# A change to a kernel

A Trainium2 kernel in raw Bass. Each change is traced through the code before it is run; then its result is given, and at the end why.

## The inputs

From the reference program:

~~~python
D_MODEL = 2048
BATCH = 1
SEQ = 1024
DEPTH = 1
D_MIX = D_MODEL
D_HGRN = D_MIX // 2
D_GLA = D_MIX - D_HGRN
HGRN_DK = 128
HGRN_HEADS = D_HGRN // HGRN_DK
HGRN_DV = D_HGRN // HGRN_HEADS
GLA_HEADS = 4
GLA_DK_TOTAL = D_GLA // 2
GLA_DK = GLA_DK_TOTAL // GLA_HEADS
GLA_DV = D_GLA // GLA_HEADS
GLA_GATE_RANK = 16
GLA_GATE_TAU = 16.0
PLE_DIM = 256
CHUNK = 64
EPS = 1e-6
IN_SPLITS = [D_HGRN, D_HGRN, D_HGRN, D_HGRN,
             GLA_DK_TOTAL, GLA_DK_TOTAL, D_GLA, D_GLA,
             GLA_GATE_RANK]
D_IN = sum(IN_SPLITS)
kernel_name = "hgrn2_gla_parallel_heads_ple"
_drawn_inputs = setup_inputs
def setup_inputs(seed: int = 0) -> dict:
    key = jax.random.key(seed)
    ks = jax.random.split(key, 16)
    f32 = jnp.float32
    nrm = lambda k, shape, s: (jax.random.normal(k, shape, f32) * s)
    gain = lambda k, shape: 1.0 + 0.02 * jax.random.normal(k, shape, f32)
    return {
        "x": jax.random.normal(ks[0], (BATCH, SEQ, D_MODEL), f32),
        "p": jax.random.normal(ks[1], (DEPTH, BATCH, SEQ, PLE_DIM), f32),
        "norm_mix_w": gain(ks[2], (DEPTH, D_MODEL)),
        "w_in": nrm(ks[3], (DEPTH, D_MODEL, D_IN), D_MODEL ** -0.5),
        "hgrn_lb": nrm(ks[4], (DEPTH + 1, D_HGRN), 0.1),
        "gla_gate_w2": nrm(ks[5], (DEPTH, GLA_GATE_RANK, GLA_DK_TOTAL), GLA_GATE_RANK ** -0.5),
        "gla_gate_b": nrm(ks[6], (DEPTH, GLA_DK_TOTAL), 0.01),
        "hgrn_norm_w": gain(ks[7], (DEPTH, D_HGRN)),
        "gla_norm_w": gain(ks[8], (DEPTH, D_GLA)),
        "w_out": nrm(ks[9], (DEPTH, D_MIX, D_MODEL), D_MIX ** -0.5),
        "ple_proj": nrm(ks[10], (DEPTH, PLE_DIM, D_MODEL), PLE_DIM ** -0.5),
        "ple_norm_w": gain(ks[11], (DEPTH, D_MODEL)),
        "ple_gate_norm_w": gain(ks[12], (DEPTH, D_MODEL)),
        "ple_gate_w": nrm(ks[13], (DEPTH, D_MODEL, D_MODEL), D_MODEL ** -0.5),
        "ple_gate_b": nrm(ks[14], (DEPTH, D_MODEL), 0.01),
        "final_norm_w": gain(ks[15], (D_MODEL,)),
    }
def setup_inputs(seed=0):
    import zlib
    import numpy as np
    out = dict(_drawn_inputs(seed))
    spreads = {}
    factors = {'norm_mix_w': 3.28,
     'hgrn_lb': 8.0,
     'gla_gate_b': 30.002,
     'hgrn_norm_w': 86.989,
     'gla_norm_w': 91.462,
     'ple_norm_w': 200.0,
     'ple_gate_norm_w': 64.0,
     'ple_gate_b': 200.0,
     'final_norm_w': 20.712}
    for name, (base, spread) in spreads.items():
        noise = np.random.default_rng([zlib.crc32(name.encode()), seed]).standard_normal(out[name].shape)
        drawn = base * np.exp(spread * noise) if base else spread * noise
        out[name] = __import__('jax').numpy.asarray(drawn.astype(out[name].dtype))
    for name, factor in factors.items():
        out[name] = (out[name] * factor).astype(out[name].dtype)
    return out
~~~

## The kernel

This version passes the check below. Parts that the changes do not touch are left out, as marked.

~~~python
from contextlib import ExitStack
import numpy as np
import concourse.bass as bass
from concourse import mybir
F32 = mybir.dt.float32
F32R = mybir.dt.float32r
U8 = mybir.dt.uint8
ALU = mybir.AluOpType
ACT = mybir.ActivationFunctionType
AX = mybir.AxisListType
P = 128
SEQ, D = 1024, 2048
KT = D // P
HALVES = 2
TH = SEQ // HALVES
C = 128
NC_ = TH // C
LEVELS = 7
NH, NG = 8, 4
HEADS = NH + NG
PLE = 256
RANK = 16
# ... lines 23 to 29 left out
I_SLABS = NH * SLABS_H + NG * SLABS_G
E_SLABS, E_TILES = 2, HALVES * KT
OUT_SLABS = 28
GATE_SLABS = OUT_SLABS
# ... lines 34 to 37 left out
S_OUT = E_SLABS + HALVES * I_SLABS
S_GATE = S_OUT + OUT_SLABS
HK = KT // 2
P1, P2, P5, P6, P7, P4, P3 = range(7)
def out_slab(n):
    return n // 4, n % 4
# ... lines 44 to 59 stand in the diff
def part_done(n, j=1):
    return tile_done(t_of(S_OUT)) + 2 * n + j
def gate_done(n, j=1):
    return part_done(OUT_SLABS + n, j)
# ... lines 64 to 66 left out
    return tile_done(t_of(g))
def act_place(a, k):
# ... lines 69 to 75 stand in the diff
def tile_done(t):
    return t + 3
def tile_free(pair):
    return pair + 2
def slab_columns():
# ... lines 81 to 85 left out
    cols = []
# ... lines 87 to 94 left out
class Steps:
    def __init__(self, eng, sem, spacer):
        self.eng, self.sem, self.n, self.spacer = eng, sem, 0, spacer
    def mark(self, ins):
        ins.then_inc(self.sem, 1)
        self.n += 1
    def wait(self):
        if self.n:
            self.eng.wait_ge(self.sem, self.n)
    def space(self):
        self.wait()
        self.mark(self.spacer())
    def fresh(self):
        self.space()
        if self.n:
# ... lines 110 to 116 stand in the diff
        def sem(name):
            return ctx.enter_context(nc.semaphore(name))
        act_hi = sb("act_hi", [P, KT, TH], F32R)
        act_lo = sb("act_lo", [P, KT, TH], F32R)
        feat = sb("feat", [P, KT, TH])
# ... lines 122 to 124 left out
        work = sb("work", [P, 22, TH])
        def unit(i, n=1):
            v = work[:, i:i + n, :]
            return v.rearrange("p n t -> p (n t)")
# ... lines 129 to 131 left out
        r_e0 = sb("r_e", [P, TH])
        glr_r, glr_t0 = sb("glr_r", [P, TH], F32R), sb("glr_t", [P, TH])
# ... lines 134 to 139 left out
        ident = sb("ident", [P, P])
# ... lines 141 to 177 left out
        g_sum = h_sum
        e_sum = [state_g[:, TH:2 * TH], x_lv2[:, :]]
# ... lines 180 to 198 stand in the diff
        head_vec = vecs[:, 32:32 + 3 * HEADS]
        g_vec = vecs[:, 32 + 3 * HEADS:32 + 3 * HEADS + 3 * KT]
# ... lines 201 to 217 left out
        PART = TH // 2
        z_g, z_m, z_1, z_2 = glr_t, x_lv2[:, :], state_g[:, TH:2 * TH], r_e0[:, :]
        z_ps = [acc[1][:, 0:PART], ms_ps[:, 0:PART]]
# ... lines 221 to 223 left out
        def tokens(part):
            return slice(part * PART, (part + 1) * PART)
# ... lines 226 to 228 left out
        ROWS_X, ROWS_E, ROWS_H, ROWS_F = (1, 2), (3, 4), (5, 6), (7, 8)
# ... lines 230 to 239 left out
        act_hi_ready, act_lo_ready = sem("act_hi_ready"), sem("act_lo_ready")
# ... lines 241 to 249 left out
        acc_ready = sem("acc_ready")
        acc_free = [sem("acc_free0"), sem("acc_free1")]
        sp_ready, ls_ready, sig_ready = sem("sp_ready"), sem("ls_ready"), sem("sig_ready")
# ... lines 253 to 268 left out
        p_loaded = [sem("p_loaded0"), sem("p_loaded1")]
        p_hi, p_lo = sem("p_hi"), sem("p_lo")
# ... lines 271 to 282 stand in the diff
        h_sq, h_added = sem("h_sq"), sem("h_added")
        g2_sq, g2_sum, g2_ready = sem("g2_sq"), sem("g2_sum"), sem("g2_ready")
        f_scaled, out_stored = sem("f_scaled"), sem("out_stored")
# ... lines 286 to 289 left out
        z_sum, z_sq, z_var, z_y0 = sem("z_sum"), sem("z_sq"), sem("z_var"), sem("z_y0")
# ... lines 291 to 297 left out
        for k in range(HK):
            FILLS_AT[(5, 5, 5, 5, 6, 6, 7, 7)[k]].append((10, k))
            for a in (11, 12, 13, 14):
                FILLS_AT[4 * (a - 9) + k // 2].append((a, k))
# ... lines 302 to 310 stand in the diff
        out_banks = [acc[0], acc[1], tr_ps, ms_ps]
        out_free = [acc_free[0], acc_free[1], sem("tr_free"), sem("ms_free")]
# ... lines 313 to 320 left out
        def gate_place(n, j):
            return n % 2 * 2 + j
        def gate_turn(n):
            base = 10 if gate_place(n, 0) else OUT_PAIR + WIDE + 10
# ... lines 325 to 335 stand in the diff
            return (0, 1, 4, 5, 6, 7, 0, 1)[k] if a == 10 else k % T_BUFS
        def fill_src(a, k):
# ... lines 338 to 341 left out
            if a == 2:
                return feat[:, (k + HK) % KT, :]
            return feat[:, k, :]
        def fill_scale(a, k):
            if a == 4:
                return 1.0 if k < HK else -1.0
            return nmix[:, k:k + 1] if a < 2 else None
        def tile_kept(q):
            return h_out[q % 4], q // 4 * 32 + 16
        def tile_stored(q):
            return h_out[q % 4], q // 4 * 32 + 32
        def t_turn(a, k):
            if a == 10:
                return k // 6
            return (a - 11) * 2 + k // T_BUFS + (2 if t_place(a, k) < 2 else 0)
# ... lines 357 to 359 left out
        def _(sp):
            W_OUT = E_SLABS + I_SLABS
            def load_slab(g, half=0):
                at = []
                if not isinstance(g, int):
                    at = [slabs[bass.ds(g - half * I_SLABS, 1), j, :, :].rearrange("o p n -> (o p) n") for j in range(2)]
                elif g >= S_OUT:
                    what, i = out_slab(g - S_OUT) if g < S_GATE else GATE_PARTS[g - S_GATE]
# ... lines 368 to 449 left out
            def load_x_tile(q):
# ... lines 451 to 453 left out
                sp.dma_start(xt_sb[q % 2], x_feat[h, c]).then_inc(xb_loaded[q % 2], 16)
            def load_e_again(j):
                if j >= len(e_back):
                    sp.wait_ge(e_added, j + 2 - len(e_back))
                sp.dma_start(e_back[j % len(e_back)], e_scratch[j]).then_inc(e_again[j % len(e_back)], 16)
            def keep_h(q):
                h, c, n, j = OUT_TILES[q]
                sp.wait_ge(out_free[out_place(n, j)], out_done(n))
                if q >= 4:
                    sp.wait_ge(*tile_stored(q - 4))
                sp.dma_start(h_kept[h, c], (feat, work)[h][:, c, :]).then_inc(h_out[q % 4], 16)
            def store_signed(q):
                h, c = OUT_TILES[q][0:2]
                sp.wait_ge(hs_ready, q + 1)
# ... lines 468 to 488 stand in the diff
            load_slab(S_OUT + 2)
            for n in range(OUT_SLABS):
# ... lines 491 to 500 left out
                if n == 7:
                    for u in range(len(e_buf)):
                        sp.wait_ge(e_stored[u], len(range(u, E_TILES, len(e_buf))) * 16)
                for j in E_AT.get(n + 1, ()):
                    load_e_again(j)
                for j in range(2):
# ... lines 507 to 530 stand in the diff
                if n + 3 < GATE_SLABS:
# ... lines 532 to 535 left out
            for part in range(2):
                for u, (n0, n1) in enumerate(((T0, T0 + 4), (T0 + 4, T1))):
                    sp.wait_ge(tok_scaled, part * NC_ + 2 * u + 2)
                    sp.dma_start(out[1, n0:n1, :, tokens(part)].rearrange("k p n -> p k n"), work[:, n0:n1, tokens(part)]
                                 ).then_inc(out_stored, 16)
                for u in range(0, KT - N_TOK, 2):
                    n = Z_ORDER[u]
                    sp.wait_ge(f_scaled, KT + part * (KT - N_TOK) + (u + 2))
                    sp.dma_start(out[1, n:n + 2, :, tokens(part)].rearrange("k p n -> p k n"), work[:, n:n + 2, tokens(part)]
                                 ).then_inc(out_stored, 16)
            sp.wait_ge(out_stored, (KT + 2 * (2 + (KT - N_TOK) // 2)) * 16)
        @block.gpsimd
        def _(pool):
            for s, credit in ((w_lo_ready, 2), (acc_ready, 2), (acc_free[0], 1), (acc_free[1], 1), (out_free[2], 1), (out_free[3], 1),
# ... lines 550 to 552 left out
            for k in range(0, KT, 2):
# ... lines 554 to 556 left out
                nc.gpsimd.tensor_tensor(x_sq[k % 8], feat[:, k, :], feat[:, k, :], ALU.mult).then_inc(x_even, 1)
# ... lines 558 to 673 left out
        def _(pe):
# ... lines 675 to 803 left out
            def row_sums(no, added, count, total):
                pe.wait_ge(added, count)
                nc.tensor.matmul(rows_ps[no][:, :], ones[:, :], total, start=True, stop=True).then_inc(rows_ready, 1)
# ... lines 807 to 875 left out
            out_hooks[26] = {2: lambda: row_sums(ROWS_H[0], h_added, 24, h_sum[0])}
            out_hooks[24] = {2: lambda: row_sums(ROWS_E[1], e_added, 2 * KT + 1, e_sum[1])}
            for n in range(OUT_SLABS):
# ... lines 879 to 886 stand in the diff
                        pe.wait_ge(out_free[at], gate_turn(n) + 1)
                    pe.wait_ge(w_hi_ready, g * 2 + (j + 1))
                    pe.wait_ge(w_lo_ready, g * 2 + (j + 3))
                    for part in (range(2) if (n, j) == (GATE_SLABS - 1, 1) else (None,)):
                        if part == 0:
                            pe.wait_ge(out_free[1], gate_freed(n - 1))
                        elif part == 1:
                            pe.wait_ge(out_free[at], gate_turn(n) + 1)
                        to, toks = (out_banks[at][:, :], slice(0, TH)) if part is None else (z_ps[part], tokens(part))
                        for k in range(HK):
                            if fill is not None and j == 0:
                                pe.wait_ge(act_hi_ready, fill_no(fill[0], fill[1] + k))
                                pe.wait_ge(act_lo_ready, fill_no(fill[0], fill[1] + k))
                            cols = slice(k * P, (k + 1) * P)
                            last = passes(to, w_hi[par][:, j, cols], w_lo[par][:, j, cols],
                                          act_hi[:, place + k, toks], act_lo[:, place + k, toks],
                                          k == 0, k == HK - 1)
                            if k == HK - 1:
                                last.then_inc(acc_ready, 1)
# ... lines 906 to 912 stand in the diff
                pe.wait_ge(g2_ready, 2 * KT - 1)
                pe.wait_ge(z_sq, part + 1)
                for u in range(2):
                    toks = slice((2 * part + u) * C, (2 * part + u + 1) * C)
                    nc.tensor.matmul(z_rows[part][:, u:u + 1], g_sum[1][:, toks], ones[:, 0:1], start=True, stop=True)
                    last = nc.tensor.matmul(z_rows[part][:, 2 + u:3 + u], z_1[:, toks], ones[:, 0:1], start=True, stop=True)
                last.then_inc(rows_ready, 1)
            def by_token(part):
                pe.wait_ge(fw_ready, N_TOK)
                if part:
                    pe.wait_ge(out_free[0], gate_freed(GATE_SLABS - 2))
                else:
                    pe.wait_ge(out_free[2], gate_freed(GATE_SLABS - 1))
# ... lines 926 to 932 stand in the diff
                pe.wait_ge(z_arg, part + 1)
                for u in range(2):
                    c = 2 * part + u
                    last = nc.tensor.matmul(z_ps[part][:, u * C:(u + 1) * C], ones[:, :], f_diag[:, c * C:(c + 1) * C], start=True, stop=True)
                last.then_inc(fbc_ready, 1)
# ... lines 938 to 944 left out
        def _(act):
            st = Steps(act, act_steps, lambda: nc.scalar.copy(act_dummy[:, :], vecs[:, 0:1]))
            A = nc.scalar.activation
# ... lines 948 to 969 left out
            def row_rsqrt(no, dst, tmp):
                act.wait_ge(rvar_ready, no)
                st.mark(A(tmp, rows_ps[no][:, :], ACT.Ln))
                st.wait()
                A(dst, tmp, ACT.Exp, scale=-0.5).then_inc(ry0_ready, 1)
            def fill_high(a, k):
                if a == 0:
                    if k == E_SPLIT:
                        act.wait_ge(acc_ready, tile_done(E_TILES - 1))
                    act.wait_ge(xn_ready, k + 1)
                elif a in GROUPS:
                    if k == 0:
                        act.wait_ge(acc_ready, part_done(4 * (a - 9) - 1))
# ... lines 983 to 989 stand in the diff
                    act.wait_ge(hs_ready, (k if k < HK else HK + k) + 1)
                    if k < HK:
                        act.wait_ge(acc_ready, part_done(OUT_SLABS - 5))
                    else:
                        if k < KT - 2:
                            act.wait_ge(act_free, 14 + ((k - HK) // 2 + 1))
                        else:
                            act.wait_ge(acc_ready, part_done(OUT_SLABS - 1))
                else:
                    if k < KT - 2:
                        act.wait_ge(act_free, {1: 0, 2: 7}[a] + (k // 2 + 1))
                    else:
                        act.wait_ge(acc_ready, slab_done({1: s_in(1), 2: S_OUT}[a] - 1))
# ... lines 1003 to 1223 left out
            def sign_tile(n, j):
                q = ENDS_AT[n, j]
                h, c = OUT_TILES[q][0:2]
                act.wait_ge(*tile_kept(q))
                scale = (pgn if (h == 0) == (c < HK) else pgn_neg)[:, c:c + 1]
                A(tile(h, c), tile(h, c), ACT.Copy, scale=scale).then_inc(hs_ready, 1)
            def out_copy(n, j):
# ... lines 1231 to 1233 left out
                if what == P1:
                    act.wait_ge(act_lo_ready, fill_no(2, c))
                    dst = feat[:, HK + c, :]
                else:
                    act.wait_ge(y_stored, HALVES * HEADS * 16 + 16)
                    dst = work[:, HK + c, :]
                u = out_place(n, j)
                nc.scalar.copy(dst, out_banks[u][:, :]).then_inc(out_free[u], 1)
            def e_square(j):
                buf = e_back[j % len(e_back)]
                act.wait_ge(e_again[j % len(e_back)], j // len(e_back) * 16 + 16)
                A(buf, buf, ACT.Square).then_inc(e_squared, 1)
# ... lines 1246 to 1259 stand in the diff
            rec_level(R, 0)
            split_weights(S_OUT + 1, 1)
# ... lines 1262 to 1284 left out
            o_squares(R, 2)
            out_copy(3, 1)
# ... lines 1287 to 1292 stand in the diff
                    row_rsqrt(ROWS_E[0], r_e[0], e_sum[0])
                if n == 25:
                    row_rsqrt(ROWS_E[1], r_e[1], e_sum[1])
# ... lines 1296 to 1302 left out
            for k in range(HK, KT):
                if k == KT - 2:
                    split_weights(S_GATE + 1, 1, (0,))
                fill_high(4, k)
# ... lines 1307 to 1333 stand in the diff
                    split_weights(S_GATE + n + 1, (n + 1) % 2, (0,))
                if after is not None:
                    g_sigmoid(after)
                if n + 1 < GATE_SLABS and n:
# ... lines 1338 to 1344 stand in the diff
                    else:
                        row_rsqrt(ROWS_F[0], f_r[0], g_sum[0])
# ... lines 1347 to 1355 stand in the diff
                st.fresh()
            bias = g_vec[:, 3 * (HK - 1):3 * (HK - 1) + 1]
            def z_sigmoid(part):
                act.wait_ge(z_arg, part + 1)
# ... lines 1360 to 1366 stand in the diff
                st.mark(A(f_tmp[:, cols], f_var[:, cols], ACT.Ln))
                st.wait()
                A(f_tok[:, cols], f_tmp[:, cols], ACT.Exp, scale=-0.5).then_inc(z_y0, 1)
            def z_token(part, u):
# ... lines 1371 to 1373 left out
                for c in range(2 * part, 2 * part + 2):
                    A(work[:, n0:n1, c * C:(c + 1) * C], tok_block(c)[u].rearrange("p (k n) -> p k n", n=C), ACT.Copy,
                      scale=f_tok[:, c:c + 1]).then_inc(tok_scaled, 1)
# ... lines 1377 to 1388 left out
        def _(vec_e):
# ... lines 1390 to 1871 left out
            def g_part(n, j):
                what, i = GATE_PARTS[n]
# ... lines 1874 to 1934 stand in the diff
                    low_weights(S_GATE + n + 1, (n + 1) % 2, (0,))
# ... lines 1936 to 1939 left out
                if after is not None:
                    g_add(after)
                if n == 2:
# ... lines 1943 to 1949 stand in the diff
                g_part(n, 0)
                if (n, 0) in G_NO:
# ... lines 1952 to 1971 stand in the diff
                cols = tokens(part)
# ... lines 1973 to 1979 stand in the diff
                st.mark(v.tensor_scalar(f_tmp[:, lo:lo + 2], z_rows[part][:, 0:2], 1.0 / D, EPS, ALU.mult, ALU.add))
                st.wait()
                v.scalar_tensor_tensor(out=f_var[:, lo:lo + 2], in0=z_rows[part][:, 2:4], scalar=1.0 / D,
                                       in1=f_tmp[:, lo:lo + 2], op0=ALU.mult, op1=ALU.add).then_inc(z_var, 1)
            def z_factor(part):
# ... lines 1985 to 1990 left out
                v.tensor_scalar(f_diag[:, (2 * part + 1) * C:(2 * part + 2) * C], ident[:, :], f_tok[:, 2 * part + 1:2 * part + 2],
                                None, ALU.mult).then_inc(diag_ready, 1)
            def z_scale(part, u0, u1):
# ... lines 1994 to 2017 stand in the diff
    j = np.arange(C)[:, None]
    out = np.zeros((C, LEVELS, 2, 2, C // 2), np.float32)
# ... lines 2020 to 2026 left out
def kernel(**inputs):
# ... lines 2028 to 2034 left out
    slabs = np.stack([ple[:, :, e, :] for e in range(2)]
                     + [slab_of(w_in, c) for c in slab_columns()]
                     + [slab_of(a["w_out"][0], c * P) for c in range(KT)]
                     + [slab_of(a["ple_gate_w"][0], c * P) for c in range(KT)])
# ... lines 2039 to 2044 left out
    g_vec = np.stack([by_tile(a["ple_gate_b"][0]), by_tile(a["ple_norm_w"][0]), by_tile(a["final_norm_w"])], axis=2)
    vec = np.concatenate([by_tile(a["norm_mix_w"][0]), by_tile(a["ple_gate_norm_w"][0]),
                          head_vec.reshape(P, -1), g_vec.reshape(P, -1), np.zeros((P, KT), np.float32)], axis=1)
    restart = np.ones((P, TH), np.float32)
# ... lines 2049 to 2065 left out
    aps = [nc.dram_tensor(f"in_{k}", v.shape, mybir.dt.from_np(v.dtype), kind="ExternalInput").ap() for k, v in arrays.items()]
    out = nc.dram_tensor("out", (HALVES, KT, P, TH), F32, kind="ExternalOutput").ap()
    e_scratch = nc.dram_tensor("e_scratch", (E_TILES, P, TH), F32, kind="Internal").ap()
    y_scratch = nc.dram_tensor("y_scratch", (HALVES, KT, P, TH), F32, kind="Internal").ap()
    w_sums = nc.dram_tensor("w_sums", (8, KT // 2, P, 1024), F32, kind="Internal").ap()
# ... lines 2071 to 2077 stand in the diff
    made[1, TOKEN_FIRST:TOKEN_FIRST + TOKEN_TILES] = by_token.reshape(TOKEN_TILES, P, NC_, P).transpose(0, 3, 2, 1).reshape(TOKEN_TILES, P, TH)
    return in_positions(made.transpose(0, 3, 1, 2).reshape(HALVES, TH, D)).reshape(1, SEQ, D)
~~~

## The check

Each version is built for the chip and then run in the instruction-level simulator with its race detector on. The run must end, and the outputs must be finite and agree with the reference within bounds. A version can fail by a data race, a semaphore race, a deadlock, NaN or inf, wrong values, a read of memory that it has not written, or a refusal by the build. The simulator fills memory that was never written with NaN and refuses most reads of bytes that still belong to an earlier tile.

## Change 1, to the kernel above

~~~diff
--- before.py
+++ after.py
@@ -44,16 +44,16 @@
 OUT_TILES = [(h, c0 + c, 4 * what + c // 2, c % 2)
              for what, h, c0 in ((P2, 0, 0), (P7, 1, HK), (P4, 0, HK), (P3, 1, 0)) for c in range(HK)]
 ENDS_AT = {(n, j): q for q, (h, c, n, j) in enumerate(OUT_TILES)}
-FILL_NO = {0: 0, 1: 16, 2: 32, 10: 48, 11: 56, 12: 64, 13: 72, 14: 80, 4: 88, 21: 104, 22: 112, 20: 120, 23: 128, 24: 136}
+FILL_NO = {0: 0, 1: 16, 2: 32, 10: 48, 11: 56, 12: 64, 13: 72, 14: 80, 4: 88, 20: 104, 21: 112, 22: 120, 23: 128, 24: 136}
 GROUPS = (10, 11, 12, 13, 14)
-GATE_GROUPS = (21, 22, 20, 23, 24)
+GATE_GROUPS = (20, 21, 22, 23, 24)
 T_BUFS = 4
 GATE_PARTS = ([(P1, 0), (P1, 1), (P2, 0), (P2, 1), (P1, 2), (P1, 3), (P2, 2), (P2, 3)]
-              + [(what, i) for what in (P6, P7, P5, P4, P3) for i in range(4)])
+              + [(what, i) for what in (P5, P6, P7, P4, P3) for i in range(4)])
 def gate_tile(n, j):
     what, i = GATE_PARTS[n]
     c = 2 * i + j
-    return {P2: (0, c), P5: (1, HK + c), P4: (0, HK + c), P3: (1, c)}.get(what)
+    return {P2: (0, c), P7: (1, HK + c), P4: (0, HK + c), P3: (1, c)}.get(what)
 G_TILES = [gate_tile(n, j) + (n, j) for n in range(GATE_SLABS) for j in range(2) if gate_tile(n, j)]
 G_NO = {(n, j): q for q, (h, c, n, j) in enumerate(G_TILES)}
 TOKEN_FIRST = HK
@@ -69,7 +69,7 @@
     if a in GROUPS:
         return (HK if a % 2 == 0 else 0) + k
     if a in GATE_GROUPS:
-        return (HK if a in (22, 23) else 0) + k
+        return (HK if a in (21, 23) else 0) + k
     return (k + HK) % KT if a == 2 else k
 def t_of(slab):
     return slab + (E_TILES - E_SLABS)
@@ -110,7 +110,7 @@
             self.eng.wait_ge(self.sem, self.n)
             self.eng.sem_clear(self.sem)
             self.n = 0
-def build(nc, x_feat, p, slabs, w_glr, w2, vec, lb_rows, masks, restart, ident_d, out, e_scratch, y_scratch, w_sums, t_sums, h_kept, h_signed):
+def build(nc, x_feat, p, slabs, w_glr, w2, vec, lb_rows, masks, restart, ident_d, out, e_scratch, y_scratch, w_sums, t_sums, h_kept, h_signed, e_ready):
     with ExitStack() as ctx:
         def sb(name, shape, dt=F32):
             return ctx.enter_context(nc.sbuf_tensor(name, shape, dt))
@@ -180,19 +180,21 @@
         r_e = [r_e0[:, :], restart_sb[:, :]]
         r_h = [glr_t, state_h[:, 0:TH]]
         f_r = [state_h[:, TH:2 * TH], glr_t]
-        e_in = [unit(16), unit(19)]
+        e_in = [unit(16), unit(19), unit(18)]
         e_back = [unit(20), unit(21), unit(18), r_e0[:, :]]
         t_in = [restart_sb[:, :], glr_t, unit(16), unit(19)] + [feat[:, 4 + u, :] for u in range(4)]
         gate_t = [state_g[:, TH:2 * TH], x_lv2[:, :], state_h[:, TH:2 * TH]]
-        sig = [unit(18), unit(20)]
         sq = [unit(17), unit(21)]
-        h_in = [glr_r[:, :].bitcast(F32), None]
+        h_in = [glr_r[:, :].bitcast(F32), None, unit(20)]
         def tile(h, c):
             return (feat if h == 0 else work)[:, bass.ds(c, 1), :].rearrange("p o n -> p (o n)")
+        def gate_at(h, c):
+            return ((feat, work)[h] if h == c // HK else (work, feat)[h])[:, c if h == c // HK else (c + HK) % KT, :]
         glr_all = sb("glr_all", [P, KT * 2 * RANK + P - 2 * RANK], F32R)
         spread = sb("spread", [2 * RANK, P])
         glr_w = glr_all[:, 0:KT * 2 * RANK].rearrange("p (k n) -> p k n", n=2 * RANK)
         h_in[1] = glr_all[:, 0:TH].bitcast(F32)
+        early = [[unit(17), unit(20), unit(21)], e_in]
         vecs = sb("vecs", [P, 32 + 3 * HEADS + 4 * KT])
         nmix = vecs[:, 0:16]
         pgn = vecs[:, 16:32]
@@ -271,12 +273,13 @@
         e_stored = [sem(f"e_stored{i}") for i in range(len(e_buf))]
         e_again = [sem(f"e_again{i}") for i in range(len(e_back))]
         e_squared, e_added = sem("e_squared"), sem("e_added")
-        e_loaded = [sem("e_loaded0"), sem("e_loaded1")]
+        e_loaded = [sem(f"e_loaded{i}") for i in range(3)]
+        early_loaded, early_stored = e_again[0:2], e_again[2:4]
         hs_ready = sem("hs_ready")
         h_out = [sem(f"h_out{i}") for i in range(4)]
         gt_copied, gt_summed = sem("gt_copied"), [sem(f"gt_summed{u}") for u in range(4)]
         gt_loaded = y_loaded[0:3]
-        logit_at = sem("logit_at")
+        logit_at, early_made = sem("logit_at"), sem("early_made")
         fw_ready = sem("fw_ready")
         rows_ready, rvar_ready, ry0_ready = sem("rows_ready"), sem("rvar_ready"), sem("ry0_ready")
         xb_loaded = [sem("xb_loaded0"), sem("xb_loaded1")]
@@ -302,9 +305,11 @@
             FILLS_AT[24 + k // 2].append((4, k))
         GATE_FILLS_AT = {n: [] for n in range(GATE_SLABS)}
         for k in range(HK):
-            GATE_FILLS_AT[6 + k // 4].append((21, k))
-            for u, a in enumerate((22, 20, 23, 24)):
+            GATE_FILLS_AT[6 + k // 4].append((20, k))
+            for u, a in enumerate((21, 22, 23, 24)):
                 GATE_FILLS_AT[8 + 4 * u + k // 2].append((a, k))
+        EARLY_AT = {n: range(HK + 3 * (n - 8), HK + 3 * (n - 8) + 3) for n in range(8, 15)}
+        MADE_EARLY = range(HK, HK + 3 * len(EARLY_AT))
         E_AT = {n: range(4 * (n - 8), 4 * (n - 8) + 4) for n in range(8, 16)}
         OUT_PAIR = t_of(S_OUT) // 2
         WIDE = 8
@@ -325,11 +330,11 @@
             return base + n // 2
         def gate_freed(n):
             return tile_free(gate_turn(n))
-        def p1_copied(c):
-            n = GATE_PARTS.index((P1, c // 2))
+        def part_copied(what, c):
+            n = GATE_PARTS.index((what, c // 2))
             return out_free[gate_place(n, c % 2)], gate_freed(n)
         def gate_use(a, k):
-            return FILL_NO[a] - FILL_NO[21] + k
+            return FILL_NO[a] - FILL_NO[20] + k
         def fill_no(a, k):
             return FILL_NO[a] + k + 1
         def t_place(a, k):
@@ -468,21 +473,38 @@
                 sp.dma_start(h_signed[h, c], (feat, work)[h][:, c, :]).then_inc(h_out[q % 4], 16)
             def load_tile(q):
                 h, c = G_TILES[q][0:2]
-                if q >= 2:
-                    sp.wait_ge(g2_sum, q - 1)
-                sp.dma_start(e_in[q % 2], e_scratch[h * KT + c]).then_inc(e_loaded[q % 2], 16)
-                sp.dma_start(h_in[q % 2], h_kept[h, c]).then_inc(e_loaded[q % 2], 16)
+                if q >= 3:
+                    sp.wait_ge(g2_sum, q - 2)
+                if q == HK:
+                    for i in range(2):
+                        sp.wait_ge(early_stored[i], HALVES * KT // 4 * 16 + (4 - i) * 3 * 16)
+                sp.dma_start(e_in[q % 3], e_ready[q] if q in MADE_EARLY else e_scratch[h * KT + c]).then_inc(e_loaded[q % 3], 16)
+                sp.dma_start(h_in[q % 3], h_kept[h, c]).then_inc(e_loaded[q % 3], 16)
+            def load_early(n):
+                turn = n // 2 - 4
+                if n == 8:
+                    sp.wait_ge(g2_ready, HK)
+                if turn:
+                    sp.wait_ge(early_stored[n % 2], HALVES * KT // 4 * 16 + turn * 3 * 16)
+                for i in range(3):
+                    h, c = G_TILES[EARLY_AT[n][i]][0:2]
+                    sp.dma_start(early[n % 2][i], e_scratch[h * KT + c]).then_inc(early_loaded[n % 2], 16)
+            def store_early(n):
+                for i in range(3):
+                    q = EARLY_AT[n][i]
+                    sp.wait_ge(early_made, q - HK + 1)
+                    sp.dma_start(e_ready[q], early[n % 2][i]).then_inc(early_stored[n % 2], 16)
             def load_gate_t(a, k):
                 u = gate_use(a, k)
                 if k == 0 and a != 24:
                     sp.wait_ge(gt_summed[a - 20], HK // 2 * 16)
                 if u >= 3:
-                    sp.wait_ge(act_lo_ready, FILL_NO[21] + u - 2)
+                    sp.wait_ge(act_lo_ready, FILL_NO[20] + u - 2)
                 src = h_signed[1, HK + k] if a == 24 else t_sums[a - 16, k]
                 sp.dma_start(gate_t[u % 3], src).then_inc(gt_loaded[u % 3], 16)
             def store_out(h, n):
                 sp.wait_ge(f_scaled, h * KT + (n + 1))
-                sp.dma_start(out[h, n], (feat, work)[h][:, n, :]).then_inc(out_stored, 16)
+                sp.dma_start(out[h, n], gate_at(h, n)).then_inc(out_stored, 16)
             load_slab(S_OUT + 1)
             load_x_tile(0)
             load_x_tile(1)
@@ -507,24 +529,32 @@
                     if (n - 1, j) in ENDS_AT:
                         keep_h(ENDS_AT[n - 1, j])
                 for j in range(2):
-                    if (n - 2, j) in ENDS_AT:
-                        store_signed(ENDS_AT[n - 2, j])
+                    if (n - 3, j) in ENDS_AT:
+                        store_signed(ENDS_AT[n - 3, j])
                 load_slab(S_OUT + n + 3)
             sp.wait_ge(logit_ready, HALVES * NG)
             sp.wait_ge(glr_ready, HALVES)
             sp.wait_ge(act_lo_ready, fill_no(14, HK - 1))
             for n in range(GATE_SLABS):
                 if n == 0:
-                    for q in (30, 31):
-                        keep_h(q)
-                    for q in (28, 29, 30, 31):
-                        store_signed(q)
-                for j in range(2):
-                    if (n, j) in G_NO:
-                        load_tile(G_NO[n, j])
+                    keep_h(30)
+                    keep_h(31)
+                if n < 3:
+                    store_signed(26 + 2 * n)
+                    store_signed(27 + 2 * n)
+                if n - 1 in EARLY_AT:
+                    store_early(n - 1)
+                if (n, 1) in G_NO:
+                    load_tile(G_NO[n, 1])
+                if (n + 1, 0) in G_NO:
+                    load_tile(G_NO[n + 1, 0])
                 if n + 1 < GATE_SLABS:
                     for a, k in GATE_FILLS_AT[n + 1]:
                         load_gate_t(a, k)
+                if n == 8:
+                    load_early(n)
+                if n + 1 in EARLY_AT and n >= 8:
+                    load_early(n + 1)
                 if n == 4:
                     sp.wait_ge(copied, 2 * HK * 64)
                     sp.wait_ge(summed, 2 * HK * 64)
@@ -879,8 +909,8 @@
                 out_parts(n, out_hooks.get(n, {}))
             def gate_parts(n, hooks):
                 g, par, what = S_GATE + n, n % 2, GATE_PARTS[n][0]
-                place = HK if what in (P2, P7, P4) else 0
-                fill = {0: (4, 0), 2: (4, HK), 8: (21, 0), 12: (22, 0), 16: (20, 0), 20: (23, 0), 24: (24, 0)}.get(n)
+                place = HK if what in (P2, P6, P4) else 0
+                fill = {0: (4, 0), 2: (4, HK), 8: (20, 0), 12: (21, 0), 16: (22, 0), 20: (23, 0), 24: (24, 0)}.get(n)
                 for j in range(2):
                     at = gate_place(n, j)
                     if n < GATE_SLABS - 1 or j == 0:
@@ -906,7 +936,7 @@
                             if j * HK + k in hooks:
                                 hooks[j * HK + k]()
             gate_hooks = {1: {4: lambda: row_sums(ROWS_H[1], h_added, 2 * KT, h_sum[1])},
-                          26: {2: lambda: row_sums(ROWS_F[0], g2_ready, KT + HK, g_sum[0])}}
+                          25: {2: lambda: row_sums(ROWS_F[0], g2_ready, KT + HK, g_sum[0])}}
             for n in range(GATE_SLABS):
                 gate_parts(n, gate_hooks.get(n, {}))
             def row_products(part):
@@ -926,7 +956,7 @@
                 for c in range(2 * part, 2 * part + 2):
                     for n in range(N_TOK):
                         to = tok_block(c)[n // 4][:, n % 4 * P:(n % 4 + 1) * P]
-                        last = nc.tensor.transpose(to, tile(1, TOKEN_FIRST + n)[:, c * C:(c + 1) * C], ident[:, :])
+                        last = nc.tensor.transpose(to, gate_at(1, TOKEN_FIRST + n)[:, c * C:(c + 1) * C], ident[:, :])
                 last.then_inc(tok_ready, 1)
             def factors(part):
                 pe.wait_ge(diag_ready, part + 1)
@@ -983,7 +1013,7 @@
                     act.wait_ge(t_in_loaded[t_place(a, k)], t_turn(a, k) * 16 + 16)
                 elif a in GATE_GROUPS:
                     if k == 0:
-                        act.wait_ge(acc_ready, gate_done({21: 5, 22: 7, 20: 11, 23: 15, 24: 19}[a]))
+                        act.wait_ge(acc_ready, gate_done({20: 5, 21: 7, 22: 11, 23: 15, 24: 19}[a]))
                     u = gate_use(a, k)
                     act.wait_ge(gt_loaded[u % 3], u // 3 * 16 + 32)
                 elif a == 4:
@@ -1246,14 +1276,11 @@
             def out_parts(n):
                 if (n - 1, 1) in ENDS_AT:
                     out_square(n - 1, 1)
-                    sign_tile(n - 1, 0)
                 if (n, 0) in ENDS_AT:
                     out_square(n, 0)
                 if out_slab(n)[0] in (P1, P5):
                     for j in range(2):
                         out_copy(n, j)
-                if (n - 1, 1) in ENDS_AT:
-                    sign_tile(n - 1, 1)
             R = HALVES * HEADS - 1
             softplus(sp_no(2, -1), acc[1][:, :], acc_ready, tile_done(t_of(S_OUT - 1)))
             sigmoid(sp_no(2, -1))
@@ -1287,6 +1314,9 @@
             st.fresh()
             for n in range(4, OUT_SLABS):
                 split_weights(S_OUT + n + 1, (n + 1) % 2)
+                for j in range(2):
+                    if (n - 2, j) in ENDS_AT:
+                        sign_tile(n - 2, j)
                 for j in E_AT.get(n, ()):
                     e_square(j)
                 if n == 21:
@@ -1307,27 +1337,32 @@
                 if k == HK + 3:
                     out_square(n, 1)
             split_weights(S_GATE + 1, 1, (1,))
-            sign_tile(n, 0)
-            sign_tile(n, 1)
+            sign_tile(n - 1, 0)
+            sign_tile(n - 1, 1)
             st.fresh()
             act.preload_act_table_set("sigmoid_and_others")
-            def p1_copy(n, j):
+            def part_copy(n, j):
                 c = 2 * GATE_PARTS[n][1] + j
                 act.wait_ge(acc_ready, gate_done(n, j))
-                act.wait_ge(*tile_stored(KT + c))
-                act.wait_ge(act_lo_ready, fill_no(4, HK + c))
                 at = gate_place(n, j)
-                nc.scalar.copy(feat[:, HK + c, :], out_banks[at][:, :]).then_inc(out_free[at], 1)
+                if GATE_PARTS[n][0] == P1:
+                    act.wait_ge(*tile_stored(KT + c))
+                    act.wait_ge(act_lo_ready, fill_no(4, HK + c))
+                    dst = feat[:, HK + c, :]
+                else:
+                    act.wait_ge(*tile_stored(HK + c))
+                    dst = work[:, HK + c, :]
+                nc.scalar.copy(dst, out_banks[at][:, :]).then_inc(out_free[at], 1)
             def g_sigmoid(q):
                 h, c = G_TILES[q][0:2]
                 act.wait_ge(logit_at, q + 1)
-                A(sig[q % 2], tile(h, c), ACT.Sigmoid, bias=g_vec[:, 3 * c:3 * c + 1]).then_inc(sig_ready, 1)
+                A(gate_at(h, c), gate_at(h, c), ACT.Sigmoid, bias=g_vec[:, 3 * c:3 * c + 1]).then_inc(sig_ready, 1)
             def g_square(q):
                 h, c = G_TILES[q][0:2]
                 act.wait_ge(g2_sum, q + 1)
-                A(sq[q % 2], tile(h, c), ACT.Square).then_inc(g2_sq, 1)
+                A(sq[q % 2], gate_at(h, c), ACT.Square).then_inc(g2_sq, 1)
                 if h == 1 and TOKEN_FIRST <= c < TOKEN_FIRST + N_TOK:
-                    A(tile(h, c), tile(h, c), ACT.Copy, scale=g_vec[:, 3 * c + 2:3 * c + 3]).then_inc(fw_ready, 1)
+                    A(gate_at(h, c), gate_at(h, c), ACT.Copy, scale=g_vec[:, 3 * c + 2:3 * c + 3]).then_inc(fw_ready, 1)
             for n in range(GATE_SLABS):
                 after = G_NO.get((n - 1, 1))
                 if n + 1 < GATE_SLABS and n:
@@ -1338,7 +1373,10 @@
                     split_weights(S_GATE + n + 1, (n + 1) % 2, (1,))
                 if after is not None:
                     g_square(after)
-                if n in (2, 27):
+                if n == 1:
+                    sign_tile(OUT_SLABS - 1, 0)
+                    sign_tile(OUT_SLABS - 1, 1)
+                if n in (2, 25):
                     act.preload_act_table_set("natural_log_exp_and_others")
                     if n == 2:
                         row_rsqrt(ROWS_H[1], r_h[1], h_sum[1])
@@ -1347,9 +1385,9 @@
                     act.preload_act_table_set("sigmoid_and_others")
                 for a, k in GATE_FILLS_AT[n]:
                     fill_high(a, k)
-                if GATE_PARTS[n][0] == P1:
+                if GATE_PARTS[n][0] in (P1, P5):
                     for j in range(2):
-                        p1_copy(n, j)
+                        part_copy(n, j)
                 if (n, 0) in G_NO:
                     g_sigmoid(G_NO[n, 0])
                     g_square(G_NO[n, 0])
@@ -1360,7 +1398,7 @@
                 A(z_2[:, tokens(part)], z_g[:, tokens(part)], ACT.Sigmoid, bias=bias).then_inc(z_sig, 1)
             def z_square(part):
                 act.wait_ge(z_sum, part + 1)
-                A(z_1[:, tokens(part)], tile(1, HK - 1)[:, tokens(part)], ACT.Square).then_inc(z_sq, 1)
+                A(z_1[:, tokens(part)], gate_at(1, HK - 1)[:, tokens(part)], ACT.Square).then_inc(z_sq, 1)
             def z_rsqrt(part):
                 cols = slice(2 * part, 2 * part + 2)
                 act.wait_ge(z_var, part + 1)
@@ -1874,61 +1912,64 @@
                 c = 2 * i + j
                 at = gate_place(n, j)
                 ps, free = out_banks[at][:, :], out_free[at]
-                if what == P1:
+                if what in (P1, P5):
                     return
                 vec_e.wait_ge(acc_ready, gate_done(n, j))
-                if what == P6:
-                    vec_e.wait_ge(*p1_copied(c))
+                if what == P2:
+                    vec_e.wait_ge(*tile_stored(c))
+                    vec_e.wait_ge(*part_copied(P1, c))
+                    v.tensor_tensor(feat[:, c, :], ps, feat[:, HK + c, :], ALU.add).then_inc(free, 1)
+                elif what == P6:
+                    vec_e.wait_ge(*part_copied(P1, c))
+                    vec_e.wait_ge(*part_copied(P5, c))
                     vec_e.wait_ge(*tile_stored(KT + HK + c))
                     v.tensor_tensor(work[:, c, :], ps, feat[:, HK + c, :], ALU.subtract).then_inc(free, 1)
-                    return
-                if what == P7:
-                    vec_e.wait_ge(out_free[gate_place(n - 4, j)], gate_freed(n - 4))
-                    v.tensor_tensor(feat[:, HK + c, :], work[:, c, :], ps, ALU.subtract).then_inc(free, 1)
-                    return
-                q = G_NO[n, j]
-                h, ct = G_TILES[q][0:2]
-                if what == P2:
-                    vec_e.wait_ge(*tile_stored(c))
-                    vec_e.wait_ge(*p1_copied(c))
-                    v.tensor_tensor(tile(h, ct), ps, feat[:, HK + c, :], ALU.add).then_inc(free, 1)
-                    return
-                vec_e.wait_ge(out_free[gate_place(n - 4, j)], gate_freed(n - 4))
-                if what == P5:
-                    vec_e.wait_ge(*tile_stored(HK + c))
+                    vec_e.wait_ge(free, gate_freed(n))
+                    st.mark(v.tensor_tensor(feat[:, HK + c, :], work[:, c, :], work[:, HK + c, :], ALU.subtract))
+                elif what == P7:
+                    st.wait()
                     st.mark(v.tensor_tensor(work[:, HK + c, :], feat[:, HK + c, :], ps, ALU.subtract))
-                    v.tensor_tensor(work[:, c, :], ps, work[:, c, :], ALU.subtract).then_inc(free, 1)
+                    v.tensor_tensor(work[:, c, :], work[:, c, :], ps, ALU.subtract).then_inc(free, 1)
                 elif what == P4:
-                    v.tensor_tensor(feat[:, HK + c, :], feat[:, HK + c, :], ps, ALU.subtract).then_inc(free, 1)
+                    v.tensor_tensor(work[:, c, :], work[:, c, :], ps, ALU.subtract).then_inc(free, 1)
                 else:
-                    v.tensor_tensor(work[:, c, :], work[:, c, :], ps, ALU.add).then_inc(free, 1)
+                    v.tensor_tensor(feat[:, HK + c, :], ps, feat[:, HK + c, :], ALU.subtract).then_inc(free, 1)
             def g_logits(n, j):
                 q = G_NO[n, j]
                 h, c = G_TILES[q][0:2]
                 vec_e.wait_ge(out_free[gate_place(n, j)], gate_freed(n))
                 st.wait()
-                v.tensor_tensor(tile(h, c), tile(h, c), r_h[h], ALU.mult).then_inc(logit_at, 1)
+                v.tensor_tensor(gate_at(h, c), gate_at(h, c), r_h[h], ALU.mult).then_inc(logit_at, 1)
             def g_embed(q):
                 h, c = G_TILES[q][0:2]
-                vec_e.wait_ge(e_loaded[q % 2], q // 2 * 32 + 32)
-                st.mark(v.scalar_tensor_tensor(out=e_in[q % 2], in0=e_in[q % 2], scalar=g_vec[:, 3 * c + 1:3 * c + 2], in1=r_e[h],
-                                               op0=ALU.mult, op1=ALU.mult))
+                vec_e.wait_ge(e_loaded[q % 3], q // 3 * 32 + 32)
+                if q not in MADE_EARLY:
+                    st.mark(v.scalar_tensor_tensor(out=e_in[q % 3], in0=e_in[q % 3], scalar=g_vec[:, 3 * c + 1:3 * c + 2], in1=r_e[h],
+                                                   op0=ALU.mult, op1=ALU.mult))
+            def early_embed(n):
+                vec_e.wait_ge(early_loaded[n % 2], HALVES * KT // 4 * 16 + (n // 2 - 3) * 3 * 16)
+                for i in range(3):
+                    h, c = G_TILES[EARLY_AT[n][i]][0:2]
+                    t = early[n % 2][i]
+                    v.scalar_tensor_tensor(out=t, in0=t, scalar=g_vec[:, 3 * c + 1:3 * c + 2], in1=r_e[h],
+                                           op0=ALU.mult, op1=ALU.mult).then_inc(early_made, 1)
             def g_sum_up(q):
                 h, c = G_TILES[q][0:2]
                 vec_e.wait_ge(sig_ready, SIG_GATE + q + 1)
                 st.wait()
-                st.mark(v.tensor_tensor(e_in[q % 2], e_in[q % 2], sig[q % 2], ALU.mult))
-                st.wait()
-                v.tensor_tensor(tile(h, c), h_in[q % 2], e_in[q % 2], ALU.add).then_inc(g2_sum, 1)
+                st.mark(v.tensor_tensor(e_in[q % 3], e_in[q % 3], gate_at(h, c), ALU.mult))
+                st.wait()
+                v.tensor_tensor(gate_at(h, c), h_in[q % 3], e_in[q % 3], ALU.add).then_inc(g2_sum, 1)
             def g_add(q):
                 h = G_TILES[q][0]
                 vec_e.wait_ge(g2_sq, q + 1)
                 v.tensor_tensor(g_sum[h], g_sum[h], sq[q % 2], ALU.add).then_inc(g2_ready, 1)
                 vec_e.wait_ge(g2_ready, q + 1)
             def f_scale(n):
-                v.scalar_tensor_tensor(out=tile(0, n), in0=tile(0, n), scalar=g_vec[:, 3 * n + 2:3 * n + 3], in1=f_r[0],
+                v.scalar_tensor_tensor(out=gate_at(0, n), in0=gate_at(0, n), scalar=g_vec[:, 3 * n + 2:3 * n + 3], in1=f_r[0],
                                        op0=ALU.mult, op1=ALU.mult).then_inc(f_scaled, 1)
             LAST = len(G_TILES) - 1
+            SCALES_AT = {25: range(0, 2), 26: range(2, 5), 27: range(5, KT)}
             for n in range(GATE_SLABS):
                 after = G_NO.get((n - 1, 1))
                 if n + 1 < GATE_SLABS and n:
@@ -1943,7 +1984,7 @@
                     row_factors(ROWS_H[1], r_h[1], h_sum[1])
                     st.mark(v.memset(g_sum[1], 0.0))
                     st.wait()
-                elif n == 27:
+                elif n == 25:
                     row_factors(ROWS_F[0], f_r[0], g_sum[0])
                 for a, k in GATE_FILLS_AT[n]:
                     fill_low(a, k)
@@ -1952,20 +1993,26 @@
                     g_logits(n, 0)
                     g_embed(G_NO[n, 0])
                     g_sum_up(G_NO[n, 0])
+                if n in EARLY_AT:
+                    early_embed(n)
+                for u in SCALES_AT.get(n, ()):
+                    if u == 9:
+                        g_add(G_NO[n, 0])
+                    f_scale(u)
                 if n < GATE_SLABS - 1:
                     g_part(n, 1)
                     if (n, 1) in G_NO:
                         g_logits(n, 1)
                         g_embed(G_NO[n, 1])
-                if (n, 0) in G_NO:
+                if (n, 0) in G_NO and n < GATE_SLABS - 1:
                     g_add(G_NO[n, 0])
                 if n < GATE_SLABS - 1:
                     st.fresh()
             c = HK - 1
             def z_product(part):
-                x = work[:, c, tokens(part)]
+                x = feat[:, HK + c, tokens(part)]
                 vec_e.wait_ge(acc_ready, gate_done(GATE_SLABS - 1, 1) + part)
-                st.mark(v.tensor_tensor(x, x, z_ps[part], ALU.add))
+                st.mark(v.tensor_tensor(x, z_ps[part], x, ALU.subtract))
                 st.wait()
                 v.tensor_tensor(z_g[:, tokens(part)], x, r_h[1][:, tokens(part)], ALU.mult).then_inc(z_arg, 1)
             def z_gate(part):
@@ -1973,7 +2020,7 @@
                 vec_e.wait_ge(z_sig, part + 1)
                 st.mark(v.tensor_tensor(z_m[:, cols], z_m[:, cols], z_2[:, cols], ALU.mult))
                 st.wait()
-                v.tensor_tensor(tile(1, c)[:, cols], h_in[LAST % 2][:, cols], z_m[:, cols], ALU.add).then_inc(z_sum, 1)
+                v.tensor_tensor(gate_at(1, c)[:, cols], h_in[LAST % 3][:, cols], z_m[:, cols], ALU.add).then_inc(z_sum, 1)
             def z_variance(part):
                 lo = 2 * part
                 vec_e.wait_ge(rows_ready, ROWS_F[1] + part)
@@ -1994,24 +2041,20 @@
                 vec_e.wait_ge(fbc_ready, part + 1)
                 vec_e.wait_ge(z_sum, part + 1)
                 for n in Z_ORDER[u0:u1]:
-                    t = tile(1, n)[:, tokens(part)]
+                    t = gate_at(1, n)[:, tokens(part)]
                     v.scalar_tensor_tensor(out=t, in0=t, scalar=g_vec[:, 3 * n + 2:3 * n + 3], in1=z_ps[part],
                                            op0=ALU.mult, op1=ALU.mult).then_inc(f_scaled, 1)
-            vec_e.wait_ge(e_loaded[LAST % 2], LAST // 2 * 32 + 32)
-            st.mark(v.scalar_tensor_tensor(out=z_m, in0=e_in[LAST % 2], scalar=g_vec[:, 3 * c + 1:3 * c + 2], in1=r_e[1],
+            vec_e.wait_ge(e_loaded[LAST % 3], LAST // 3 * 32 + 32)
+            st.mark(v.scalar_tensor_tensor(out=z_m, in0=e_in[LAST % 3], scalar=g_vec[:, 3 * c + 1:3 * c + 2], in1=r_e[1],
                                            op0=ALU.mult, op1=ALU.mult))
             z_product(0)
             z_product(1)
             z_gate(0)
             z_gate(1)
-            for u in range(0, 6):
-                f_scale(u)
             z_variance(0)
             z_factor(0)
             z_variance(1)
             z_factor(1)
-            for u in range(6, KT):
-                f_scale(u)
             z_scale(0, 0, KT - N_TOK)
             z_scale(1, 0, KT - N_TOK)
 def level_masks():
@@ -2071,7 +2114,8 @@
     t_sums = nc.dram_tensor("t_sums", (8, KT // 2, P, TH), F32, kind="Internal").ap()
     h_kept = nc.dram_tensor("h_kept", (HALVES, KT, P, TH), F32, kind="Internal").ap()
     h_signed = nc.dram_tensor("h_signed", (HALVES, KT, P, TH), F32, kind="Internal").ap()
-    build(nc, *aps, out, e_scratch, y_scratch, w_sums, t_sums, h_kept, h_signed)
+    e_ready = nc.dram_tensor("e_ready", (E_TILES, P, TH), F32, kind="Internal").ap()
+    build(nc, *aps, out, e_scratch, y_scratch, w_sums, t_sums, h_kept, h_signed, e_ready)
     r = run_bass_kernel_spmd(nc, [{f"in_{k}": v for k, v in arrays.items()}], core_ids=[0])
     made = r.results[0]["out"].copy()
     by_token = made[1, TOKEN_FIRST:TOKEN_FIRST + TOKEN_TILES]
~~~

### Trace

1. The hunks in order.
- Tables: `FILL_NO`, `GATE_GROUPS`, `GATE_PARTS` and `gate_tile` put P5 before P6, and P7 now finishes (1, HK+c). `act_place` follows.
- `build` takes a DRAM tensor `e_ready`.
- Buffers: `e_in` and `h_in` get a third entry. `sig` goes. `gate_at` and `early` come in.
- Semaphores: three `e_loaded`, a new `early_made`; `early_loaded` and `early_stored` alias `e_again`.
- Tables `EARLY_AT`, `MADE_EARLY`, `part_copied`, and a new base for `gate_use`.
- SP: `load_tile` by threes, `load_early`, `store_early`, `store_out` through `gate_at`. In the out loop `store_signed` moves from slab n-2 to n-3. The gate prologue is spread over n = 0, 1, 2.
- PE: `place`, `fill`, the hook at 25, transposes through `gate_at`.
- ACT: `sign_tile` moves from `out_parts` to the loop at n-2, with the rest later. `part_copy` also copies P5. The sigmoid is in place.
- Vector: new `g_part` algebra, `early_embed`, earlier `f_scale`, `z_product` in `feat`.
- Host: allocates `e_ready`.

2. Gate algebra. P1 is copied to `feat[HK+c]`, P5 to `work[HK+c]`. P6 gives `work[c]` = P6-P1 and `feat[HK+c]` = P6-P1-P5. P7 gives `work[HK+c]` = P6-P1-P5-P7 and `work[c]` = P6-P1-P7. P4 leaves P6-P1-P7-P4 in `work[c]`. P3 leaves P3-P6+P1+P5 in `feat[HK+c]`. The old code gave the same four sums: its P5 step made P6-P1-P7-P5, its P3 step P5-P6+P1+P3. `gate_at(0, HK+c)` is `work[c]`, `gate_at(1, c)` is `feat[HK+c]`, `gate_at(1, HK+c)` is `work[HK+c]`. The sums agree with their places.

3. Gate order. Slabs 8 to 11 are P5, 12 to 15 P6, 16 to 19 P7, 20 to 23 P4, 24 to 27 P3. `fill` has 20 at slab 8, 21 at 12, 22 at 16. `place` is HK for P2, P6, P4, and `act_place` gives HK to groups 21 and 23. `FILL_NO` runs 104, 112, 120 in that order. This closes.

4. Signed tiles on ACT. `OUT_TILES` gives P2 (value 1) q = 0..7 at n = 4 + c//2, so slab 4 has q 0, 1; slab 5 has 2, 3; slab 6 has 4, 5; slab 7 has 6, 7. P7 (value 4) has q 8..15 in slabs 16..19, P4 q 16..23 in 20..23, P3 q 24..31 in 24..27. ACT signs slab n-2 within 4..27, hence up to slab 25. After the loop it signs slab 26, and in gate slab 1 slab 27. `hs_ready` still rises in q order, and each q is signed once.

5. Signed tiles on SP. The loop stores slab n-3, up to slab 24 (q 25). Gate n = 0 stores 26, 27; n = 1 stores 28, 29; n = 2 stores 30, 31. Every q is stored once. Does each `keep_h` wait for something already issued?

6. `keep_h(q)` has `if q >= 4: sp.wait_ge(*tile_stored(q - 4))`, and `tile_stored(q)` is `h_out[q % 4], q // 4 * 32 + 32`. Each keep adds 16 and each signed store adds 16 to the same `h_out[q % 4]`. In one trip of the SP loop the order is `keep_h(ENDS_AT[n - 1, j])` for both j, then `store_signed(ENDS_AT[n - 3, j])` for both j.
- n = 5: keep 0, 1. `h_out[0]` gets 16. Slab 2 has no end.
- n = 6: keep 2, 3. Slab 3 has no end, so nothing is stored.
- n = 7: keep 4 first. It waits for `tile_stored(0)`, that is `h_out[0]` at 32. Only keep 0 has raised it, to 16. The other 16 belong to `store_signed(0)`, which stands for slab 4 = 7-3, later in this same trip on SP.

7. Can anything else supply the missing 16? The printed users of `h_out` that increment are `keep_h` and `store_signed`, both in the SP program. ACT only waits on it, in `sign_tile` by `tile_kept`. Before the change slab 4 was stored at n = 6 (n-2), a trip ahead of keep 4, and the wait was met. Lines 491 to 500 are left out, but they are unchanged; a second store of q 0 there would also have unbalanced the exact counts of the passing version. SP therefore waits at n = 7 for an increment from a DMA it has not issued. SP executes its program in order, so this holds on every schedule.

8. The same pattern recurs at the tail. `keep_h(30)` at gate n = 0 needs `h_out[2]` at 26//4*32+32 = 224. Seven keeps (2 to 26) and six stores (2 to 22) make 208, and `store_signed(26)` comes after it. This is a second cycle, reached only if the first did not exist.

9. What the others do. `load_slab(S_OUT + n + 3)` follows the blocked wait, so slab S_OUT + 10 never arrives. PE runs out of weights, and the other engines wait behind it. Nothing releases SP.

10. Stores at the end. `z_scale` now scales `gate_at(1, n)`, which is `feat[HK+n]` for n < 8. The printed, unchanged store is `sp.dma_start(out[1, n:n+2, ...], work[:, n:n + 2, tokens(part)])` for `Z_ORDER` tiles. `TOKEN_FIRST` is HK, so the tiles that are not by token include 0 to 7. `work[0..7]` holds the (0, HK+c) tiles, finite and already scaled. That would put wrong values in `out[1, 0..7]`, but only if the kernel got that far.

11. Early embed. `EARLY_AT` covers n 8..14 with q 8..28 by threes. `load_early(8)` waits for `g2_ready` at HK. Buffers `unit(17)` and `unit(21)` are also `sq`; P2 tiles q 0..7 use `sq`, and the next `g_square` is q 8 at slab 16 (P7). `load_tile(8)` waits for `early_stored[i]` at base 128 plus (4-i)*48, which is 4 turns for even n and 3 for odd n, matching seven values of n. This closes.

12. Operand legality and early races. The new VectorE P6 step reads two SBUF tiles starting in partition 0, and each PSUM form takes one PSUM input, as the Trainium skill's PSUM page requires. Before out slab 7, ACT does its signing in a later trip, still behind `tile_kept`; nothing printed there loses its ordering. The semaphore total grows by two, and the full count cannot be formed.

13. Weighing. The keep-before-store cycle at out slab 7 is certain and is met first. The wrong store source of step 10 is certain in content but lies behind it. The forecast is a hang of SP at `keep_h(4)`, with all the engines stopping after it.

Verdict before the run: it deadlocks (chance of passing: 2 in 100).

### Result

The version deadlocked.

~~~text
DeadlockException: Deadlock detected!
simulate(): machine quiescent with 12 timeline(s) still parked — deadlock:
  Core 0: SP waits for an instruction of its own.
  The program has branches, so an instruction said to be still to come may never run.
  Core 0: SP is stuck at I-897 (DMACopy, kernel.py:469): h_out0 (Sem211) is 16 and must be >= 32. SP I-897 (DMACopy, kernel.py:469) would add 16, but SP is stuck at it; 14 more instructions would add to it.
  Core 0: PL is stuck at I-1994 (DMACopy, kernel.py:647): act_lo_ready (Sem119) is 56 and must be >= 57. DVE I-15176 (TensorTensor, kernel.py:1453) would add 1, but comes 8 instructions after I-15164, where DVE is stuck; 87 more instructions would add to it.
  Core 0: PE is stuck at I-7019 (EventSemaphore, just before kernel.py:706): acc_free0 (Sem145) is 81 and must be >= 82. ACT I-11
~~~

## Trying a fix

Steps 6 to 8 found it: SP waits in keep_h(4) with h_out0 at 16, needing 32, ahead of its own store_signed(0). Stores must precede keeps in out slabs and gate 0. Step 10's store must read feat[HK+n], as gate_at says.

~~~diff
--- before.py
+++ after.py
@@ -527,9 +527,9 @@
                     load_e_again(j)
                 for j in range(2):
+                    if (n - 3, j) in ENDS_AT:
+                        store_signed(ENDS_AT[n - 3, j])
+                for j in range(2):
                     if (n - 1, j) in ENDS_AT:
                         keep_h(ENDS_AT[n - 1, j])
-                for j in range(2):
-                    if (n - 3, j) in ENDS_AT:
-                        store_signed(ENDS_AT[n - 3, j])
                 load_slab(S_OUT + n + 3)
             sp.wait_ge(logit_ready, HALVES * NG)
@@ -537,10 +537,10 @@
             sp.wait_ge(act_lo_ready, fill_no(14, HK - 1))
             for n in range(GATE_SLABS):
+                if n < 3:
+                    store_signed(26 + 2 * n)
+                    store_signed(27 + 2 * n)
                 if n == 0:
                     keep_h(30)
                     keep_h(31)
-                if n < 3:
-                    store_signed(26 + 2 * n)
-                    store_signed(27 + 2 * n)
                 if n - 1 in EARLY_AT:
                     store_early(n - 1)
@@ -572,5 +572,5 @@
                     n = Z_ORDER[u]
                     sp.wait_ge(f_scaled, KT + part * (KT - N_TOK) + (u + 2))
-                    sp.dma_start(out[1, n:n + 2, :, tokens(part)].rearrange("k p n -> p k n"), work[:, n:n + 2, tokens(part)]
+                    sp.dma_start(out[1, n:n + 2, :, tokens(part)].rearrange("k p n -> p k n"), (feat, work)[n // HK][:, HK + n % HK:HK + n % HK + 2, tokens(part)]
                                  ).then_inc(out_stored, 16)
             sp.wait_ge(out_stored, (KT + 2 * (2 + (KT - N_TOK) // 2)) * 16)
~~~

A store of slab n-3 needs only signs that ACT makes in trip n-1, after keeps that SP issued in trip n-2, so no cycle remains; at gate 0 the signs of 26 and 27 come from ACT's last out trip. The final store then reads the tiles that z_scale wrote. The risk is a race on unit(18) or unit(20), or a left-out user of the old tile places. The printed counts agree, so a pass is likelier than not. Chance of passing: 73 in 100.

The patched version passed the check.

The run confirms that the three hunks together pass; none was run alone, so the store hunk is not proven, and the patched version was not run on a chip. The patch cures the cycle. "Stores must precede keeps" is too strong: in the kernel above, the store of slab `n - 2` stands behind the keeps and passed. Given up is slack: from out slab 7 on, `keep_h` often waits for a store issued in the same trip, ahead of `load_slab`.

## Why change 1 failed

The rule comes from the code: an in-order program cannot pass a wait that only its own later instruction meets. Before the change the store at `n - 2` protected these lines, because it had been issued a trip ahead of the keep that waits for it. A chip would hang too: the Trainium skill's DMA page puts semaphore waits on the issuing sequencer, before dispatch. This was not run on a chip.

The trace in hindsight. The forecast was right, by the right cause. Step 6 decided it, and step 7 closed the other sources.

Step 9 is false in "PE runs out of weights": the message has PE waiting for `acc_free0`, at 81 and needing 82. Its "the other engines wait behind it" is not borne out either: the message has Pool waiting for an increment of Vector, and names ACT for the one PE lacks. Why ACT stopped is cut off.

Step 8 counts right (208 against 224). The same order also stands in trips 8 and 19 to 27: keep 28 in trip 27, for one, waits for `store_signed(24)` and precedes it.

Step 7 passed over left-out lines on an argument about counts; the message's remaining 14 bears it out: eight keeps and eight stores, less keep 0 and the stuck keep 4. Its "ACT only waits on it, in `sign_tile` by `tile_kept`" leaves out waits: `part_copy` on ACT and `g_part` on Vector wait on `tile_stored`. None of them increments `h_out`, so its conclusion stands.

Step 10's second fault is real in the code. The patched version does not have it: for n < HK its store reads `feat` from `HK + n`. That hunk needs pairs of `Z_ORDER` that do not straddle `HK`; `Z_ORDER` is left out, and only the passing outputs bear this out. Its effect was not run in the failing version.

To carry over. When a change moves a wait, or an increment that the wait counts, within one engine's in-order program, check for each trip that every increment which only that program can supply is issued ahead of the wait. With a rotating semaphore, the order within the trip, the slab whose store the trip issues (`n - 2` or `n - 3` here) and the length of the rotation decide this together.
